# A change to a kernel

A Trainium2 kernel in Tile. Each change is traced through the code before it is run; then its result is given, and at the end why.

## The inputs

From the reference program:

~~~python
D_MODEL = 1024
BATCH = 1
SEQ = 256
DEPTH = 2
N_META = 16
NORM_EPS = 1e-6
ATTN_HEAD_DIM = 64
ATTN_HEADS = D_MODEL // ATTN_HEAD_DIM
ATTN_KV_HEADS = ATTN_HEADS // 8
ATTN_GROUPS = ATTN_HEADS // ATTN_KV_HEADS
ATTN_WIDTH = ATTN_HEADS * ATTN_HEAD_DIM
ATTN_KV_WIDTH = ATTN_KV_HEADS * ATTN_HEAD_DIM
ATTN_IN = 2 * ATTN_WIDTH + 2 * ATTN_KV_WIDTH
WINDOW = 128
ATTN_BLOCK = 128
DN_HEAD_DIM_K = 128
DN_HEAD_DIM_V = 128
DN_K_HEADS = D_MODEL // DN_HEAD_DIM_K
DN_V_HEADS = 2 * DN_K_HEADS
DN_KEY_WIDTH = DN_K_HEADS * DN_HEAD_DIM_K
DN_VALUE_WIDTH = DN_V_HEADS * DN_HEAD_DIM_V
DN_CONV = 4
DN_CHUNK = 64
DN_CONV_WIDTH = 2 * DN_KEY_WIDTH + DN_VALUE_WIDTH
DN_IN = DN_CONV_WIDTH + DN_VALUE_WIDTH + 2 * DN_V_HEADS
N_ATTN_LAYERS = (DEPTH + 1) // 2
N_DN_LAYERS = DEPTH // 2
DEPTH_2 = 1
BLOCK = 128
HEAD_DIM = 64
A_HEADS = D_MODEL // 256
A_V_DIM = 2 * HEAD_DIM
A_WIDTH = A_HEADS * A_V_DIM
B_HEADS = D_MODEL // 128
B_KV_HEADS = max(1, B_HEADS // 4)
EPS = 1e-6
def setup_inputs(seed=0):
    out = dict(first_inputs(seed))
    for name, value in second_inputs(seed + 1).items():
        if name != "x":
            out[name + "_2"] = value
    return out
def setup_inputs(seed=0):
    import zlib
    import numpy as np
    out = dict(_drawn_inputs(seed))
    spreads = {}
    factors = {'attn_norm_w': 8.0,
     'attn_q_norm_w': 8.0,
     'attn_k_norm_w': 8.0,
     'attn_sinks': 55.12,
     'dn_norm_w': 5.325,
     'dn_o_norm_w': 32.525,
     'norm_mix_2': 11.847,
     'lambda_q1_2': 200.0,
     'lambda_k1_2': 3.212,
     'lambda_q2_2': 21.84,
     'subln_gain_2': 200.0,
     'sink_logits_2': 64.0,
     'norm_ffn_2': 19.686,
     'norm_final_2': 23.005,
     'lambda_k2_2': 8.0}
    for name, (base, spread) in spreads.items():
        noise = np.random.default_rng([zlib.crc32(name.encode()), seed]).standard_normal(out[name].shape)
        drawn = base * np.exp(spread * noise) if base else spread * noise
        out[name] = __import__('jax').numpy.asarray(drawn.astype(out[name].dtype))
    for name, factor in factors.items():
        out[name] = (out[name] * factor).astype(out[name].dtype)
    return out
~~~

## The kernel

This version passes the check below. Parts that the changes do not touch are left out, as marked.

~~~python
import contextlib
import numpy as np
import concourse.bacc as bacc
import concourse.bass as bass
import concourse.tile as tile
from concourse import mybir
from concourse.bass_utils import run_bass_kernel_spmd
F32 = mybir.dt.float32
F32R = mybir.dt.float32r
AF = mybir.ActivationFunctionType
ALU = mybir.AluOpType
AX = mybir.AxisListType
D = 1024
KT = D // 128
NM = 16
S = 256
T = NM + S
# ... lines 18 to 24 left out
BIG = 1e30
# ... lines 26 to 28 left out
C_ATTN, C_DN, C_MIX, C_FFN = 0, 8, 16, 24
# ... lines 30 to 35 left out
class View:
# ... lines 37 to 58 left out
    def rearrange(self, *a, **k):
        return self._more(lambda x: x.rearrange(*a, **k))
    def bitcast(self, d):
        return View(self.tile, self.box, self.dims, self.steps + ((lambda x: x.bitcast(d)),), self.plain)
    def unsqueeze(self, d):
        return self._more(lambda x: x.unsqueeze(d))
# ... lines 65 to 105 left out
class Plan:
    def __init__(self, tc, sbuf, psum, slots):
        self.tc, self.nc, self.sbuf, self.psum, self.slots = tc, tc.nc, sbuf, psum, slots
        self.ops = []
# ... lines 110 to 116 left out
    def tile(self, shape, dtype=F32, tag=None, space="sbuf"):
        t = VTile(shape, dtype, tag, space, None)
        return View(t, tuple((0, s) for s in shape), tuple(range(len(shape))))
    def bank(self, tag):
        return self.tile([128, 512], F32, tag, "psum")
# ... lines 122 to 171 left out
    def mm(self, out, w, x, start=True, stop=True, after=(), n=None, fast=False, loose=False):
        m, n = out.parts, n or out.free
        passes = 1 if fast else 4
        kw = dict(start=start, stop=stop)
        if loose:
            kw["skip_group_check"] = True
        return self._rec("pe", "tensor", "matmul", (out, w, x), kw,
                         passes * max(m, n) / 2.4 + 3, [w, x], [out], after=after,
                         cols=passes * n * w.parts / 128)
# ... lines 181 to 186 left out
    def tr(self, out, src, ident):
        return self._rec("pe", "tensor", "transpose", (out, src, ident), {},
                         2 * max(out.free, src.parts) / 2.4 + 3, [src, ident], [out],
                         cols=2 * out.free * src.parts / 128)
    def act(self, out, src, func, bias=None, scale=None, accum=None, n=None, after=()):
        kw = dict(func=func)
        reads, writes = [src], [out]
        dur = 51 if isinstance(src, View) and src.tile.space == "psum" else 93
        if bias is not None:
            kw["bias"] = bias
            reads.append(bias)
            dur += 93 * isinstance(bias, View)
        if scale is not None:
            kw["scale"] = scale
            reads.append(scale)
            dur += 93 * isinstance(scale, View)
        if accum is not None:
            kw["accum_out"] = accum
            writes.append(accum)
            dur += 93
        return self._rec("act", "scalar", "activation", (out, src), kw,
                         dur + (n or out.free) / 1.2, reads, writes, table=TABLES.get(func), after=after)
# ... lines 209 to 214 left out
    def tt(self, out, a, b, op, n=None, eng="dve"):
        return self._dve("tensor_tensor", (out, a, b), dict(op=op), n or out.free, [a, b], [out], eng=eng)
# ... lines 217 to 233 left out
    def copy(self, out, a, n=None):
        return self._dve("tensor_copy", (out, a), {}, n or out.free, [a], [out], 2.0)
    def memset(self, out, v, eng="pool"):
        if eng == "pool":
            return self._rec("pool", "gpsimd", "memset", (out, v), {}, 100 + out.free / 0.96, [], [out])
        return self._rec("dve", "vector", "memset", (out, v), {}, 69 + out.free / 1.92, [], [out])
    def dma(self, out, src, nbytes, q="sync", slow=1.0, after=()):
        eng = {"sync": "sp", "scalar": "act", "gpsimd": "pool"}[q]
        dur = {"sp": 450.0, "act": 457.0, "pool": 1040.0}[eng]
        return self._rec(eng, q, "dma_start", (out, src), {}, dur, [src], [out],
                         xfer=slow * nbytes / 360.0, after=after)
# ... lines 245 to 381 left out
                            t.mem = pool.tile(list(t.shape), t.dtype, tag=t.tag, name=t.tag,
                                              bufs=self.slots[t.tag])
                r = o.emit()
                if TRACE is not None:
                    TRACE[getattr(getattr(r, "ins", r), "name", "?")] = (o, _)
# ... lines 387 to 393 stand in the diff
LAST = 4
TILED = {"b": 0, "d": 0}
RUSH = {}
WARM = 1
FIRST = 2
LEAD = 15
SHIFT = {"P": -10, "R": 10, "b": -20, "d": 60, "m": 60, "r": -20, "s": 40, "w": 20, "y": -40, "z": -30}
DVE_A = (0, 2, 4, 6)
# ... lines 402 to 404 left out
class Net:
# ... lines 406 to 413 left out
    def constants(self):
        p, a = self.p, self.a
        self.vec = self.const("vec", [128, N_VEC])
        p.dma(self.vec[:, 0:C_CONV], a["vec"][:, 0:C_CONV], 512 * C_CONV, "scalar")
        self.ident = self.const("ident", [128, 128])
        p.dma(self.ident, a["ident"], 65536, "gpsimd")
        p.dma(self.vec[:, C_CONV:], a["vec"][:, C_CONV:], 512 * (N_VEC - C_CONV), "gpsimd")
        self.pad = [self.const(f"pad{i}", [128, 256]) for i in range(4)]
        self.ones_d = self.const("ones_d", [128, 128])
        p.memset(self.ones_d, -0.5 / D)
        self.ones_h = self.const("ones_h", [128, 128])
        p.memset(self.ones_h, -0.5 / 128)
        self.eps = self.const("eps", [128, 4])
        p.memset(self.eps[:, 0:1], EPS)
# ... lines 428 to 434 stand in the diff
        p.memset(self.bd[64:128, 64:128], -0.5)
        for t in self.pad:
            p.memset(t, 0.0)
    def col(self, c):
        return self.vec[:, c:c + 1]
    def unit(self, src, n=1024):
# ... lines 441 to 444 left out
        for c in range(0, n, step):
            p.dma(raw[:, c:c + step], src[:, c:c + step], 512 * step)
# ... lines 447 to 468 left out
    def mm3(self, ps, wh, wl, xh, xl, first, last, after=(), loose=False):
        p = self.p
        f = p.mm(ps, wh, xh, first, False, fast=True, after=after, loose=loose)
        p.mm(ps, wh, xl, False, False, fast=True, loose=loose)
        p.mm(ps, wl, xh, False, last, fast=True, loose=loose)
        return f
    def project(self, src, x, t0=0, m=128, tag="mm", kt=KT):
        xh, xl = x
        cut = self.unit(src, kt * m)
        n = xh.box[2][1] - t0
        ps = self.p.bank(tag)[0:m, 0:n]
        for k in range(kt):
            self.mm3(ps, *cut(k * m, m), xh[:, k, t0:t0 + n], xl[:, k, t0:t0 + n],
# ... lines 482 to 515 left out
    def warm(self, func, after=()):
        self.p.act(self.p.tile([128, 4], F32, "sm")[:, 0:1], self.eps[:, 2:3], func, after=after)
    def rms(self, h, n, late=0, dve=(), tiled=False, bank="aux"):
        p = self.p
        ps = p.bank(bank)[:, 0:n]
# ... lines 521 to 537 left out
        if tiled:
            part = p.tile([128, T], F32, "sq")[:, 0:n]
            p.act(part, ps, AF.Copy, scale=-1.0)
# ... lines 541 to 543 left out
        rstd = p.tile([128, T], F32, "rstd")[:, 0:n]
        p.act(rstd, ps, AF.Abs_reciprocal_sqrt, scale=-2.0, bias=self.eps[:, 0:1])
        self.newton(rstd, ps, -0.5 * EPS, rstd)
        return rstd
    def rms_in(self, h, wcol, n=T, rush=0, **how):
# ... lines 549 to 552 left out
        for k in range(KT):
            p.act(xh[:, k, :], h[:, k, :], AF.Identity, scale=self.col(wcol + k))
            p.stt(xl[:, k, :], h[:, k, :], self.col(wcol + k), xh[:, k, :].bitcast(F32),
                  ALU.mult, ALU.subtract)
        rstd = self.rms(h, n, **how)
        p.late += rush
        return (xh, xl), rstd
# ... lines 560 to 574 left out
    def attention(self, h):
# ... lines 576 to 578 left out
        x, rstd = self.rms_in(h, C_ATTN, dve=DVE_A)
        def head_norm(ps, raw, ss):
            p.tt(raw, ps, rstd, ALU.mult)
# ... lines 582 to 585 left out
            p.act(ss, s, AF.Copy)
        kT = p.tile([128, T], F32, "c")
        kss = p.tile([128, T], F32, "c")
        kr = p.tile([128, T], F32, "c")
        head_norm(self.project(a["w_a"][:, 0], x), kT, kss)
# ... lines 591 to 612 stand in the diff
        qr = p.tile([128, 8, T], F32, "U")
        for g in range(2):
            gs = slice(4 * g, 4 * g + 4)
            for j in range(4 * g, 4 * g + 4):
                head_norm(self.project(a["w_a"][:, 2 + j], x), qT[:, j, :], qss[:, j, :])
            if g == 0:
                p.act(kr, kss, AF.Abs_reciprocal_sqrt, scale=-2.0 / 64, bias=self.eps[:, 0:1])
                p.ts(kss, kss, 1.0 / 64, ALU.mult)
                self.newton(kr, kss, -0.5 * EPS, kr)
                keys = p.stt(kT, kT, self.col(C_KN), kr, ALU.mult, ALU.mult)
                for e in range(2):
                    es, os_ = slice(64 * e, 64 * e + 64), slice(64 - 64 * e, 128 - 64 * e)
                    p.act(kh[es, e, :], kT[es], AF.Copy)
                    p.tt(kl[es, e, :], kT[es], kh[es, e, :].bitcast(F32), ALU.subtract)
                    for t in (kh, kl):
                        p.dma(t[os_, e, :], t[es, e, :], 64 * 4 * T, "gpsimd")
            p.act(qr[:, gs, :], qss[:, gs, :], AF.Abs_reciprocal_sqrt, scale=-2.0, bias=self.eps[:, 1:2])
            for j in range(4 * g, 4 * g + 4):
                self.newton(qr[:, j, :], qss[:, j, :], -32 * EPS, qr[:, j, :])
                p.stt(qT[:, j, :], qT[:, j, :], self.col(C_QN), qr[:, j, :], ALU.mult, ALU.mult)
# ... lines 633 to 637 left out
        def gate(j):
            half = p.tile([128, T], F32, "c")
            p.stt(half, self.project(a["w_a"][:, 10 + j], x), 0.5, rstd, ALU.mult, ALU.mult)
            p.act(sg[:, j, :], half, AF.Tanh)
            p.stt(sg[:, j, :], sg[:, j, :], 1.0, half, ALU.add, ALU.mult)
# ... lines 643 to 655 stand in the diff
            sm = p.tile([128, 4], F32, "sm")[:, 0:2]
            sink = self.vec[:, C_SINKM:C_SINKM + 2]
            wide = [128, 2, NM]
            p.red(m, t, ALU.max)
            p.tt(m, m, sink, ALU.max)
            p.tt(t, t, m.unsqueeze(2).to_broadcast(wide), ALU.subtract)
            p.tt(e0, sink, m, ALU.subtract)
            p.act(t, t, AF.Exp)
            p.act(e0, e0, AF.Exp)
            p.red(sm, t, ALU.add)
            p.tt(sm, sm, e0, ALU.add)
            p.recip(sm, sm)
            p.tt(t, t, sm.unsqueeze(2).to_broadcast(wide), ALU.mult)
# ... lines 669 to 680 stand in the diff
            p.dma(bias, a["bias_a"][:, j], 128 * 832 * 4, after=(keys,))
            m = p.tile([128, 4], F32, "sm")
            PP = p.tile([128, 2, 2, T], F32, "sys")
            wide = (144, T)
            for e in range(2):
                es = slice(64 * e, 64 * e + 64)
                os_ = slice(64 - 64 * e, 128 - 64 * e)
                q2 = p.tile([128, 256], F32R, "oh")
                p.act(q2[es], qT[es, j, NM:T], AF.Copy)
                p.tt(q2[os_], qT[es, j, NM:T], q2[es].bitcast(F32), ALU.subtract)
                sps, after = p.bank("aux"), ()
                for c0, w in ((0, 144), (144, T)):
                    q = q2[:, 0:128] if w == 144 else q2[:, 128:256]
                    p.mm(sps[:, c0:c0 + w], q, kh[:, e, 0:w], True, False, fast=True, after=after)
                    after = (p.mm(sps[:, c0:c0 + w], q, kl[:, e, 0:w], False, True, fast=True),)
                for b, c in enumerate((slice(0, 144), slice(144, 416))):
                    q = 2 * e + b
                    p.ttr(PP[:, e, b, 0:wide[b]], sps[:, c], bias[:, e, c], ALU.add, ALU.max,
# ... lines 699 to 701 left out
            pT = p.tile([128, 2, 384], F32, "M")
            pm = p.tile([128, 2, 2, NM], F32, "bv0")
            p.tt(pm, PP[:, :, :, 0:NM].rearrange("p e b k -> p b e k"),
                 sm.rearrange("p (e b) -> p b e", e=2).unsqueeze(3).to_broadcast([128, 2, 2, NM]),
                 ALU.mult, n=64)
            for e in range(2):
# ... lines 708 to 711 left out
                for i, (b, c0) in enumerate(((0, 16), (1, 16), (1, 144))):
                    p.tr(tps[:, i * 128:i * 128 + 128], PP[:, e, b, c0:c0 + 128], self.ident)
                p.act(pT[:, e, :], tps[:, 0:384], AF.Copy)
            tps = p.bank("aux")
            p.tr(tps[0:64, 0:128], pm.rearrange("p b e k -> p (b e k)"), self.ident)
            pM = self.pad[j % 2][:, 0:128]
            p.act(pM[0:64], tps[0:64, 0:128], AF.Copy)
            ops = p.bank("aux")
            first = p.mm(ops[:, 0:128], VM[:, 0, :], pM, True, False, loose=True)
            p.mm(ops[:, 128:256], VM[:, 1, :], pM, False, False, after=(first,), loose=True)
            with p.together():
                for i in range(2):
                    for e in range(2):
                        ec = slice(64 * e, 64 * e + 64)
                        p.mm(ops[ec, 128 * i:256], V[:, i, ec], pT[:, e, 256 * i:256 + 128 * i], False, i == 1, loose=True)
            p.act(osb[:, j, :], ops[:, 0:256], AF.Copy)
# ... lines 728 to 748 left out
    def deltanet(self, h):
        p, a = self.p, self.a
        keep = self.spill(h, T)
        mask = p.tile([128, 128], F32, "mask")
        p.dma(mask, a["mask"], 65536, "gpsimd")
        triu = p.tile([128, 128], F32, "mask")
        p.dma(triu, a["triu"], 65536, "gpsimd")
        x, rstd = self.rms_in(h, C_DN, tiled=TILED.get('b', True), rush=RUSH.get('b', 0))
        def conv(ps, ch, out, t0):
            n, t1 = T - t0, T - ps.box[1][1]
            cb = p.tile([128, T + 4], F32, "c")
            if t0 < 3:
                p.memset(cb[:, 0:3], 0.0)
            p.tt(cb[:, 3 + t1:3 + T], ps, rstd[:, t1:T], ALU.mult)
            acc = p.tile([128, T], F32, "c")[:, 0:n]
            tap = lambda i: self.col(C_CONV + 32 * i + ch)
            p.act(acc, cb[:, 3 + t0:3 + T], AF.Identity, scale=tap(3))
            for i in (2, 1, 0):
                p.stt(acc, cb[:, i + t0:i + T], tap(i), acc, ALU.mult, ALU.add)
            p.act(out, acc, AF.Silu)
        one = self.eps[:, 3:4]
        tok = lambda: p.tile([128, 2, 16], F32, "tok")
        tok0 = lambda: p.tile([16, 16], F32, "tok")
        def square_sums(src, group, t0):
            ps = p.bank("aux")
            for i, j in enumerate(group):
                sq = p.tile([128, T], F32, "sq")
                p.act(sq[:, t0:T], src[:, j, :], AF.Square)
                for n in range(2):
                    p.mm(ps[:, 4 * n + i:4 * n + i + 1], sq[:, NM + 128 * n:NM + 128 * n + 128], one)
                if t0 == 0:
                    p.mm(ps[0:NM, 8 + i:9 + i], sq[:, 0:NM], one)
            return ps
        def rsqrt_small(ss, c, shape, scale):
            r = p.tile(shape, F32, "tok")
            r2 = p.tile(shape, F32, "tok")
            p.act(r, ss, AF.Abs_reciprocal_sqrt, scale=-2.0, bias=c)
            p.tt(r2, r, r, ALU.mult)
            p.stt(r2, ss, scale, r2, ALU.add, ALU.mult)
            p.stt(r, r2, 1.5, r, ALU.add, ALU.mult)
            return r
        def by_head(r, n=None):
            if n is None:
                return r.unsqueeze(2).to_broadcast([16, 8, 2])
            return r[:, n, :].unsqueeze(2).to_broadcast([128, 8, 2])
        def heads2(t, n=None):
# ... lines 795 to 803 stand in the diff
        nbt, nbg = tok(), tok()
        gb = [p.tile([128, 8, T], F32, "U") for _ in range(2)]
        dec = [p.tile([128, 16, 128], F32, "U") for _ in range(2)]
        dec0 = p.tile([16, 16, NM], F32, "m0")
        kT = p.tile([128, 8, T], F32, "U")
        qT = p.tile([128, 8, S], F32, "U")
        ssk = p.tile([128, 2, 8], F32, "tok")
        ssk0 = p.tile([16, 8], F32, "tok")
        ssq = p.tile([128, 2, 8], F32, "tok")
        bsys = p.tile([128, 32], F32, "bsys")
        AT = [p.tile([128, 16, 128], F32, "U") for _ in range(2)]
        U = AT
        U0 = p.tile([128, 4, 128], F32, "u0")
        T64 = p.tile([128, 2, 16, 64], F32, "U")
        sz = [p.tile([128, 16, 128], F32, "U") for _ in range(2)]
        rt = p.tile([128, 2], F32, "tok")
# ... lines 820 to 827 stand in the diff
            return gb[h // 8][:, h % 8, c]
        def gates():
            w = p.tile([128, 1024], F32, "raw")[:, 0:256]
            p.dma(w, a["w_ba"], 131072)
            ps = p.bank("mm")[:, 0:T]
# ... lines 833 to 840 left out
            p.tt(rows, ps, rstd, ALU.mult)
            fold = p.tile([128, 32], F32, "fold")
            for q in range(4):
                rs = slice(32 * q, 32 * q + 32)
                p.copy(fold[rs], self.ident[rs, rs])
            ps = p.bank("aux")
# ... lines 847 to 857 stand in the diff
            y, u, ln, d = t3(), t3(), t3(), t3()
            bc = lambda c: self.vec[:, c:c + 16].unsqueeze(1).to_broadcast([128, 3, 16])
            p.tt(g, ba[:, :, 16:32], bc(C_DT), ALU.add, n=48)
            p.act(y, g, AF.Abs)
            p.act(y, y, AF.Exp, scale=-1.0)
# ... lines 863 to 869 left out
            p.ts(g, g, 0.0, ALU.max)
            p.tt(g, g, ln, ALU.add)
            ea = p.tile([128, 16], F32, "tok")
            p.act(ea, self.vec[:, C_ALOG:C_ALOG + 16], AF.Exp)
            p.stt(g, g, -1.0, ea.unsqueeze(1).to_broadcast([128, 3, 16]), ALU.mult, ALU.mult, n=48)
# ... lines 875 to 887 stand in the diff
            for i in range(2):
                src = scr_g[8 * i:8 * i + 8, :]
                p.dma(gb[i], View(src.tile, src.box, src.dims, src.steps + (
                    lambda x: x.unsqueeze(0).to_broadcast([128, 8, T]),), False), 128 * 8 * T * 4, "sync")
            p.act(eg, gc, AF.Exp)
            for i in range(2):
                hs = slice(8 * i, 8 * i + 8)
                p.tt(elg[:, hs], gb[i][:, :, 143], gc[:, 0, hs], ALU.subtract)
                p.tt(elg0[:, hs], gb[i][0:16, :, 15], gc0[:, hs], ALU.subtract)
                p.act(egl[:, hs], gb[i][:, :, 143], AF.Exp, n=8)
            p.act(elg, elg, AF.Exp)
            p.act(elg0, elg0, AF.Exp)
        def decays(i):
            n, hs = i // 4, range(4 * (i % 4), 4 * (i % 4) + 4)
            for h_ in hs:
                p.stt(dec[n][:, h_, :], gbh(h_, slice(NM + 128 * n, NM + 128 * n + 128)),
                      gc[:, n, h_:h_ + 1], mask, ALU.subtract, ALU.min)
            v = dec[n][:, hs[0]:hs[0] + 4, :]
            p.act(v, v, AF.Exp)
        def meta_decays():
            for i in range(2):
                hs = slice(8 * i, 8 * i + 8)
                p.tt(dec0[:, hs, :], gb[i][0:16, :, 0:NM],
                     gc0[:, hs].unsqueeze(2).to_broadcast([16, 8, NM]), ALU.subtract)
            p.tt(dec0, dec0, mask[0:16, 0:16].unsqueeze(1).to_broadcast([16, 16, NM]), ALU.min)
            p.act(dec0, dec0, AF.Exp)
        def key(j):
            conv(self.project(a["w_b"][:, j], x), 8 + j, kT[:, j, :], 0)
            if j % 4 == 3:
                gs = slice(j - 3, j + 1)
                ps = square_sums(kT, range(j - 3, j + 1), 0)
                p.act(ssk[:, :, gs], ps[:, 0:8].rearrange("p (n j) -> p n j", n=2), AF.Copy, n=8)
                p.act(ssk0[:, gs], ps[0:NM, 8:12], AF.Copy)
        def query(j):
            conv(self.project(a["w_b"][:, 8 + j], x, NM - 4), j, qT[:, j, :], NM)
            if j % 4 == 3:
                gs = slice(j - 3, j + 1)
                ps = square_sums(qT, range(j - 3, j + 1), NM)
                p.act(ssq[:, :, gs], ps[:, 0:8].rearrange("p (n j) -> p n j", n=2), AF.Copy, n=8)
            if j == 7:
                p.ts(ssq, ssq, 128 * EPS, ALU.mult, -64 * EPS * EPS, ALU.add)
# ... lines 929 to 943 stand in the diff
            for n in range(2):
                p.dma(bsys[64 * n:64 * n + 64], scr_b[n].rearrange("h (b c) -> (h b) c", c=32), 8192, "sync")
            p.ts(nbt, br, -1.0, ALU.mult)
            p.tt(nbg, eg, nbt, ALU.mult)
            p.tt(heads2(elg), heads2(elg), by_head(rk, 0), ALU.mult, n=16)
            p.tt(heads2(elg0), heads2(elg0), by_head(rk0), ALU.mult, n=16)
        def solve(sys, be, u, n, m):
            p.stt(sys, sys, -1.0, be.unsqueeze(1).to_broadcast([m, n, n]), ALU.mult, ALU.mult)
# ... lines 952 to 954 left out
            for s in range(n - 1):
                w = n - 1 - s
                tmp = p.tile([128, 256], F32, "tmp")[0:m, 0:(s + 1) * w].rearrange("p (i c) -> p i c", c=w)
                p.tt(tmp, u[:, 0:s + 1, s].unsqueeze(2).to_broadcast([m, s + 1, w]),
                     sys[:, s, s + 1:n].unsqueeze(1).to_broadcast([m, s + 1, w]), ALU.mult, n=(s + 1) * w)
                p.tt(u[:, 0:s + 1, s + 1:n], u[:, 0:s + 1, s + 1:n], tmp, ALU.add)
        def meta_system():
            rk, rk0 = done["rk"], done["rk0"]
            at0 = p.tile([16, 16, NM], F32, "m0")
            ps0 = p.bank("aux")
            for j in range(8):
                p.mm(ps0[0:16, 16 * j:16 * j + 16], kT[:, j, 0:NM], kT[:, j, 0:NM])
            p.tt(at0.rearrange("s (j e) c -> s j e c", e=2),
                 ps0[0:16, 0:128].rearrange("s (j c) -> s j c", c=16).unsqueeze(2).to_broadcast([16, 8, 2, 16]),
                 dec0.rearrange("s (j e) c -> s j e c", e=2), ALU.mult, n=256)
            p.tt(at0.rearrange("s (j e) c -> s j e c", e=2), at0.rearrange("s (j e) c -> s j e c", e=2),
                 rk0.unsqueeze(2).unsqueeze(3).to_broadcast([16, 8, 2, 16]), ALU.mult, n=256)
            scr_m = p.tile([16, 16, 16], F32, None, "dram")
            p.dma(scr_m.rearrange("h s c -> s h c"), at0, 16384, "sync", 8.0)
            sys0 = p.tile([16, 16, 16], F32, "m0")
            u0s = p.tile([16, 16, 16], F32, "m0")
            p.dma(sys0, scr_m, 16384, "sync")
            solve(sys0, brow[:, 0:NM], u0s, 16, 16)
            scr_n = p.tile([16, 16, 16], F32, None, "dram")
            p.copy(sys0, u0s.rearrange("p i c -> p c i"), n=256)
            p.dma(scr_n, sys0, 16384, "sync")
            for q in range(4):
                v = scr_n.rearrange("(g q) c i -> q c g i", q=4)[q]
                p.dma(U0[32 * q:32 * q + 16, :, 32 * q:32 * q + 16], v, 4096, "sync", 8.0)
        scr_a = p.tile([2, 16, 4, 32, 32], F32, None, "dram")
        def system(i):
            rk = done["rk"]
            n, j = i // 8, i % 8
            c = slice(NM + 128 * n, NM + 128 * n + 128)
            ps = p.bank("aux")[:, 0:128]
            p.mm(ps, kT[:, j, c], kT[:, j, c])
            p.stt(AT[n][:, 2 * j:2 * j + 2, :], ps.unsqueeze(1).to_broadcast([128, 2, 128]),
                  rk[:, n, j:j + 1], dec[n][:, 2 * j:2 * j + 2, :], ALU.mult, ALU.mult)
            if j == 7:
                for b in range(4):
                    q = slice(32 * b, 32 * b + 32)
                    p.dma(scr_a[n, :, b].rearrange("h s c -> s h c"), AT[n][q, :, q], 65536, "sync", 2.0)
        def inverses():
            sysb = p.tile([128, 32, 32], F32, "sys")
            us = p.tile([128, 32, 32], F32, "sys")
            p.dma(sysb, scr_a.rearrange("n h b s c -> (n h b) s c"), 524288, "sync")
            solve(sysb, bsys, us, 32, 128)
            scr_u = p.tile([2, 16, 4, 32, 32], F32, None, "dram")
            p.dma(scr_u.rearrange("n h b s c -> (n h b) s c"), us, 524288, "sync")
            ts_ = sysb
            p.copy(ts_, us.rearrange("p i c -> p c i"))
            scr_t = p.tile([2, 16, 4, 32, 32], F32, None, "dram")
            p.dma(scr_t.rearrange("n h b s c -> (n h b) s c"), ts_, 524288, "sync")
            p.memset(T64, 0.0)
            for n in range(2):
                for b in range(4):
                    q = slice(32 * b, 32 * b + 32)
                    p.dma(U[n][q, :, q], scr_u[n, :, b].rearrange("h s c -> s h c"), 65536, "sync", 2.0)
                    if b < 3:
                        o = slice(32, 64) if b == 1 else slice(0, 32)
                        p.dma(T64[q, n, :, o], scr_t[n, :, b].rearrange("h s c -> s h c"), 65536, "sync", 2.0)
        def weights(j):
            rk = done["rk"]
            for n in range(2):
                ps = p.bank("aux")[:, 0:128]
                p.mm(ps, kT[:, j, NM + 128 * n:NM + 128 * n + 128], qT[:, j, 128 * n:128 * n + 128])
                v = dec[n][:, 2 * j:2 * j + 2, :]
                p.stt(v, ps.unsqueeze(1).to_broadcast([128, 2, 128]), rk[:, n, j:j + 1], v,
                      ALU.mult, ALU.mult)
# ... lines 1024 to 1037 stand in the diff
        def values(j):
            bv = p.tile([128, 2, 2, 128], F32, "bv")
            bv0 = self.pad[2 + j % 2]
            for e in range(2):
                h_ = 2 * j + e
                vT = p.tile([128, T], F32, "c")
                conv(self.project(a["w_b"][:, 16 + h_], x), 16 + h_, vT, 0)
                ps = p.bank("aux")
                for n in range(2):
                    p.tr(ps[:, 128 * n:128 * n + 128], vT[:, NM + 128 * n:NM + 128 * n + 128], self.ident)
                p.tr(ps[0:NM, 256:384], vT[:, 0:NM], self.ident)
                for n in range(2):
                    p.act(bv[:, n, e, :], ps[:, 128 * n:128 * n + 128], AF.Copy, scale=bt[:, n, h_:h_ + 1])
                q = 32 * (h_ % 4)
                p.act(bv0[q:q + NM, 128 * e:128 * e + 128], ps[0:NM, 256:384], AF.Copy, scale=bt0[:, h_:h_ + 1])
            return bv, bv0
        def gate(g_):
            acc = [p.bank("mm") for _ in range(2)]
            for kk in range(0, KT, 2):
                cut = self.unit(a["w_bz"][:, g_, kk // 2])
                for k in (kk, kk + 1):
                    hi, lo = cut(512 * (k - kk), 512)
                    for n in range(2):
                        c = slice(NM + 128 * n, NM + 128 * n + 128)
# ... lines 1062 to 1064 left out
            for n in range(2):
                p.act(sz[n][:, 4 * g_:4 * g_ + 4, :].rearrange("p h d -> p (h d)"), acc[n], AF.Silu,
                      scale=rt[:, n:n + 1], n=512)
        def merge(n):
            X = p.tile([128, 16, 32], F32, "x1")
            for b in (0, 2):
                lo_, hi_ = slice(32 * b, 32 * b + 32), slice(32 * b + 32, 32 * b + 64)
                bk = p.bank("aux")
                with p.together():
                    for h_ in range(16):
                        p.mm(bk[hi_, 32 * h_:32 * h_ + 32], AT[n][lo_, h_, hi_], T64[lo_, n, h_, 0:32])
                p.tt(X[hi_], bk[hi_, :].rearrange("p (h i) -> p h i", i=32),
                     nbt[hi_, n, :].unsqueeze(2).to_broadcast([32, 16, 32]), ALU.mult, n=512)
                bk = p.bank("aux")
                with p.together():
                    for h_ in range(16):
                        p.mm(bk[lo_, 32 * h_:32 * h_ + 32], X[hi_, h_, :], U[n][hi_, h_, hi_])
                p.act(U[n][lo_, :, hi_], bk[lo_, :].rearrange("p (h i) -> p h i", i=32), AF.Copy, n=512)
                if b == 0:
                    bk = p.bank("aux")
                    with p.together():
                        for h_ in range(16):
                            p.mm(bk[hi_, 32 * h_:32 * h_ + 32], U[n][hi_, h_, hi_], X[hi_, h_, :])
                    p.act(T64[hi_, n, :, 0:32], bk[hi_, :].rearrange("p (h i) -> p h i", i=32), AF.Copy, n=512)
            lo_, hi_ = slice(0, 64), slice(64, 128)
            for g_ in range(2):
                hs = slice(8 * g_, 8 * g_ + 8)
                X2 = p.tile([128, 8, 64], F32, "M")
                bk = p.bank("aux")
                with p.together():
                    for i in range(8):
                        h_ = 8 * g_ + i
                        p.mm(bk[hi_, 64 * i:64 * i + 64], AT[n][lo_, h_, hi_], T64[lo_, n, h_, :])
# ... lines 1098 to 1100 left out
                with p.together():
                    for i in range(8):
                        h_ = 8 * g_ + i
                        p.mm(bk[lo_, 64 * i:64 * i + 64], X2[hi_, i, :], U[n][hi_, h_, hi_])
                p.act(U[n][lo_, hs, hi_], bk[lo_, :].rearrange("p (h i) -> p h i", i=64), AF.Copy, n=512)
        def heads(j, bv, bv0, ot, ss):
# ... lines 1107 to 1110 left out
            for n in range(2):
# ... lines 1112 to 1115 left out
                for e in range(2):
                    h_ = 2 * j + e
# ... lines 1118 to 1121 left out
                o1 = p.tile([128, 2, 128], F32, "o1")
                for e in range(2):
                    h_ = 2 * j + e
# ... lines 1125 to 1141 left out
                if n == 0:
# ... lines 1143 to 1145 left out
                    for e in range(2):
                        ec = slice(128 * e, 128 * e + 128)
                        h_ = 2 * j + e
# ... lines 1149 to 1151 left out
        def output(j):
# ... lines 1153 to 1159 left out
            g_ = j // 2
# ... lines 1161 to 1165 left out
            for i in range(4):
                for n in range(2):
                    v = sz[n][:, 4 * g_ + i, :]
# ... lines 1169 to 1171 left out
        steps = {"b": (1, gates), "d": (8, decays), "e": (1, meta_decays), "k": (8, key), "r": (1, key_norms), "x": (1, meta_system), "a": (16, system), "y": (1, inverses),
                 "q": (8, query), "w": (8, weights), "t": (8, tokens), "z": (4, gate), "m": (2, merge),
                 "s": (1, first_states), "v": (8, value), "h": (8, output)}
# ... lines 1175 to 1181 left out
        def lhs(k):
            ps = p.bank("aux")[:, 0:S]
            for n in range(2):
                p.tr(ps[:, 128 * n:128 * n + 128], sz[n][:, k, :], self.ident)
            xh = p.tile([128, S], F32R, "oh")
            xl = p.tile([128, S], F32R, "oh")
            p.act(xh, ps, AF.Identity, scale=self.col(C_ON))
# ... lines 1189 to 1192 left out
        for m, ps in enumerate(self.project_k(a["w_bo"], 16, lhs)):
            p.tt(hout[:, m, NM:T], ps, res[:, m, :], ALU.add)
        return hout
    def second_mixer(self, h):
        p, a = self.p, self.a
        keep = self.spill(h[:, :, NM:T], S)
        x, rstd = self.rms_in(h, C_MIX, tiled=TILED.get('c', True), rush=RUSH.get('c', 0))
        rq = rstd[:, NM:T]
        kh, kl = [[p.tile([128, w, 2, T], F32R, "U") for w in (4, 1)] for _ in range(2)]
        qs = [p.tile([128, 8, S], F32R, "U") for _ in range(2)]
        def key(i, t):
            k = p.tile([128, T], F32, "c")
            p.tt(k, self.project(a["w_c"][:, t], x), rstd, ALU.mult)
            g = i // 4
            for e in range(2):
                es = slice(64 * e, 64 * e + 64)
                hi, lo = kh[g][es, i % 4, e, :], kl[g][es, i % 4, e, :]
                p.act(hi, k[es], AF.Copy)
                p.tt(lo, k[es], hi.bitcast(F32), ALU.subtract)
            if i >= 3:
                for e in range(2):
                    es, os_ = slice(64 * e, 64 * e + 64), slice(64 - 64 * e, 128 - 64 * e)
                    for t_ in (kh[g], kl[g]):
                        p.dma(t_[os_, :, e, :], t_[es, :, e, :], 64 * 4 * T * t_.box[1][1], "gpsimd")
        for i in range(4):
            key(i, i)
        V = p.tile([128, 2, 5, 128], F32, "U")
        V0 = p.tile([128, 5, 128], F32, "ktok")
        p.memset(V0, 0.0)
        key(4, 8)
        for i, t in enumerate((4, 5, 6, 7, 9)):
            vT = p.tile([128, T], F32, "c")
            p.tt(vT, self.project(a["w_c"][:, t], x), rstd, ALU.mult)
            ps = p.bank("aux")
            for n, (t0, w) in enumerate(KEY_TILES):
# ... lines 1228 to 1242 stand in the diff
            for e in range(2):
                es, os_ = slice(64 * e, 64 * e + 64), slice(64 - 64 * e, 128 - 64 * e)
                p.act(qs[e][es, i, :], q[es], AF.Copy)
                p.tt(qs[e][os_, i, :], q[es], qs[e][es, i, :].bitcast(F32), ALU.subtract)
        lam = p.tile([128, 2, 64], F32, "c")
        es = p.tile([128, 4], F32, "sm")[:, 0:2]
# ... lines 1249 to 1251 left out
        p.red(es, lam, ALU.add)
        p.act(es, es, AF.Exp)
        p.stt(nl, es[:, 0:1], -1.0, es[:, 1:2], ALU.mult, ALU.add)
# ... lines 1255 to 1275 left out
        def turn(src, n, pT):
            ps = p.bank("aux")
            for i, (t0, w) in enumerate(KEY_TILES[:2]):
                p.tr(ps[:, 128 * i:128 * i + 128], src[:, t0:t0 + w], self.ident)
# ... lines 1280 to 1282 left out
        ss = p.tile([128, 4, S], F32, "M")
        r = p.tile([128, 4, S], F32, "M")
        for hd in range(HD):
            bias = p.tile([128, 2, T], F32, "M")
            p.dma(bias, a["bias_d"][:, :, hd], 128 * 2 * T * 4)
            pT = p.tile([128, 2, 2, 128], F32, "x1")
            ps0 = p.bank("aux")
            for n in range(2):
# ... lines 1291 to 1297 left out
                p.tr(ps0[0:NM, 128 * n:128 * n + 128], w[:, 0:NM], self.ident)
# ... lines 1299 to 1312 left out
        for j in range(4):
            bias = p.tile([128, 2, 2, T], F32, "M")
            p.dma(bias, a["bias_w"][:, j], 128 * 4 * T * 4)
            pT = [p.tile([128, 2, 2, 128], F32, "x1") for _ in range(2)]
            ps0 = p.bank("aux")
            for n in range(2):
# ... lines 1319 to 1321 left out
                pm = p.tile([128, 2, 2, NM], F32, "bv0")[:, 0]
# ... lines 1323 to 1332 left out
            with p.together():
                for i in range(2):
                    for e in range(2):
                        ec = slice(64 * e, 64 * e + 64)
# ... lines 1337 to 1346 left out
        p.act(r, ss, AF.Abs_reciprocal_sqrt, scale=-2.0)
# ... lines 1348 to 1367 left out
        for m, ps in enumerate(self.project_k(a["w_co"], 8, lambda k: (gh[:, k, :], gl[:, k, :]))):
            p.tt(hout[:, m, :], ps, res[:, m, :], ALU.add)
        return hout
    def ffn(self, h, out):
        p, a = self.p, self.a
        x, rstd = self.rms_in(h, C_FFN, S, tiled=TILED.get('d', True), bank=TILED.get('db','aux'), rush=RUSH.get('d', 0))
        self.roomy = ROOMY
        res = [[p.tile([128, 512], F32, t) for _ in range(2)] for t in ("bv", "sys")]
# ... lines 1376 to 1424 left out
            self.fin = p.tile([128, 8, 128], F32, "ktok").rearrange("p a b -> p (a b)")
# ... lines 1426 to 1436 left out
        p.act(r, v, AF.Abs_reciprocal_sqrt, scale=-2.0, bias=self.eps[:, 0:1])
# ... lines 1438 to 1456 left out
def shape_tables():
# ... lines 1458 to 1481 left out
    return dict(
        ident=np.eye(128, dtype=f), bias_a=np.ascontiguousarray(bias_a.astype(f).reshape(128, 2, 8, 416).transpose(0, 2, 1, 3)), bias_m=bias_m.astype(f),
        bias_d=np.ascontiguousarray(bias_d.astype(f)),
        bias_w=np.ascontiguousarray(bias_w.astype(f).reshape(128, 2, 2, 4, T).transpose(0, 3, 1, 2, 4)),
        mask=np.where(upper, f(BIG), f(-BIG)).astype(f), triu=upper.astype(f))
def layout(i):
# ... lines 1488 to 1529 left out
    ba, bb = i["w_branch_a_2"][0], pairs(i["w_branch_b_2"][0], 0, 8, 64)
# ... lines 1531 to 1562 left out
        with tc.tile_pool(name="sbuf", bufs=1) as sbuf, \
# ... lines 1564 to 1572 left out
~~~

## The check

Each version is built for the chip and then run in the instruction-level simulator with its race detector on. The run must end, and the outputs must be finite and agree with the reference within bounds. A version can fail by a data race, a semaphore race, a deadlock, NaN or inf, wrong values, a read of memory that it has not written, or a refusal by the build. The simulator fills memory that was never written with NaN and refuses most reads of bytes that still belong to an earlier tile. Tile gives a tile its slot at its first write; tiles of one tag take their slots in the order in which the code first writes them, while other ready work may be reordered; a deadlock over slots is found when the kernel is built.

## Change 1, to the kernel above

~~~diff
--- before.py
+++ after.py
@@ -387,7 +387,7 @@
 SLOTS = {
     "mm": 4, "aux": 4,
     "U": 11, "M": 3, "sys": 2, "raw": 3, "hi": 5, "lo": 5, "c": 8, "sq": 4, "rstd": 1, "sm": 8, "x1": 2,
-    "mask": 2, "tok": 26, "o1": 2, "row": 2, "t3": 6, "ba": 1, "m0": 3, "bsys": 1, "fold": 1,  "u0": 1, "tmp": 2, "bv": 2, "bv0": 2, "kt0": 1, "vm": 1, "w0": 1, "ktok": 1,
+    "mask": 2, "tok": 26, "o1": 2, "row": 2, "t3": 6, "ba": 1, "m0": 3, "bsys": 1, "fold": 1,  "u0": 1, "tmp": 2, "bv": 2, "bv0": 2, "kt0": 1, "vm": 1, "w0": 1, "elgq": 1, "ktok": 1,
     "S": 2, "vn": 2, "vs": 2, "r": 2, "oh": 4, "V0": 1, "lam": 4,
 }
 WEIGHTS = [0.69, 0.7, 0.7, 0.61]
@@ -428,7 +428,6 @@
         p.memset(self.eps[:, 1:2], 64 * EPS)
         p.memset(self.eps[:, 2:3], 1.0)
         p.memset(self.eps[:, 3:4], -0.5)
-        self.unity = self.eps[0:1, 2:3]
         self.bd = self.const("bd", [128, 128])
         p.memset(self.bd, 0.0)
         p.memset(self.bd[0:64, 0:64], -0.5)
@@ -591,22 +590,18 @@
         vT = p.tile([128, T], F32, "c")
         p.tt(vT, self.project(a["w_a"][:, 1], x), rstd, ALU.mult)
         V = p.tile([128, 3, 128], F32, "x1")
+        p.memset(V[:, 2, :], 0.0)
         vps = p.bank("aux")
         for i, (t0, n) in enumerate(KEY_TILES):
             p.tr(vps[0:n, i * 128:(i + 1) * 128], vT[:, t0:t0 + n], self.ident)
         p.act(V[:, 0:2, :], vps[:, 0:256], AF.Copy)
         p.act(V[0:NM, 2, :], vps[0:NM, 256:384], AF.Copy)
-        sel = p.tile([16, 4, 64], F32, "c")
-        p.memset(sel, 0.0)
         VM = p.tile([128, 2, 128], F32, "vm")
         p.memset(VM, 0.0)
         for b in range(2):
-            mps = p.bank("aux")
             for e in range(2):
-                q = 2 * b + e
-                p.copy(sel[:, q, 32 * b + 16 * e:32 * b + 16 * e + 16], self.ident[0:16, 0:16])
-                p.mm(mps[0:64, 64 * e:64 * e + 64], sel[:, q, :], V[0:NM, 2, 64 * e:64 * e + 64])
-            p.act(VM[0:64, b, :], mps[0:64, 0:128], AF.Copy)
+                q, ec = 32 * b + 16 * e, slice(64 * e, 64 * e + 64)
+                p.dma(VM[q:q + NM, b, ec], V[0:NM, 2, ec], 4096, "gpsimd")
         qT = p.tile([128, 8, T], F32, "U")
         qss = p.tile([128, 8, T], F32, "U")
         kh, kl = [p.tile([128, 2, T], F32R, "bv") for _ in range(2)]
@@ -643,13 +638,14 @@
         def meta():
             biasm = p.tile([128, 2, NM], F32, "c")
             p.dma(biasm, a["bias_m"], 16384, "gpsimd", after=(keys,))
-            qm = p.tile([128, 8, NM], F32, "c")
-            p.copy(qm, qT[:, :, 0:NM])
             t = p.tile([128, 2, NM], F32, "c")
             for e in range(2):
                 es = slice(64 * e, 64 * e + 64)
+                qm = p.tile([128, 8, NM], F32, "c")
+                p.memset(qm, 0.0)
+                p.copy(qm[es], qT[es, :, 0:NM])
                 sps = p.bank("aux")[:, 0:NM]
-                p.mm(sps, qm[es].rearrange("p j t -> p (j t)"), kT[es, 0:NM])
+                p.mm(sps, qm.rearrange("p j t -> p (j t)"), kT[:, 0:NM])
                 p.tt(t[:, e, :], sps, biasm[:, e, :], ALU.add)
             m = p.tile([128, 4], F32, "sm")[:, 0:2]
             e0 = p.tile([128, 4], F32, "sm")[:, 0:2]
@@ -669,12 +665,13 @@
             pps = p.bank("aux")
             for e in range(2):
                 p.tr(pps[0:NM, 128 * e:128 * e + 128], t[:, e, :], self.ident)
-            pm = p.tile([NM, 256], F32, "x1")
-            p.act(pm, pps[0:NM, 0:256], AF.Copy)
+            pm = p.tile([128, 256], F32, "x1")
+            p.memset(pm, 0.0)
+            p.act(pm[0:NM], pps[0:NM, 0:256], AF.Copy)
             ops = p.bank("aux")
             for e in range(2):
                 ec = slice(64 * e, 64 * e + 64)
-                p.mm(ops[ec, 0:128], V[0:NM, 2, ec], pm[:, 128 * e:128 * e + 128])
+                p.mm(ops[ec, 0:128], V[:, 2, ec], pm[:, 128 * e:128 * e + 128])
             p.act(om, ops[:, 0:128], AF.Copy)
         def pair(j):
             bias = p.tile([128, 2, 416], F32, "M")
@@ -795,9 +792,8 @@
             v = t if n is None else t[:, n, :]
             return v.rearrange("p (j e) -> p j e", e=2)
         row = lambda: p.tile([16, T], F32, "row")
-        id16 = self.ident[0:16, 0:16]
         beta, g = [p.tile([128, 3, 16], F32, "t3") for _ in range(2)]
-        bt, bt0, gt, gt0 = beta[:, 0:2, :], beta[0:NM, 2, :], g[:, 0:2, :], g[0:NM, 2, :]
+        bt, bt0, gt = beta[:, 0:2, :], beta[0:NM, 2, :], g[:, 0:2, :]
         gc, gc0, gr, brow = tok(), tok0(), row(), row()
         eg, elg, elg0 = tok(), p.tile([128, 16], F32, "tok"), tok0()
         egl = p.tile([128, 16], F32, "tok")
@@ -820,8 +816,7 @@
         ktok = p.tile([128, 8, 128], F32, "ktok")
         kt0 = p.tile([128, 4, 128], F32, "kt0")
         W0 = p.tile([128, 4, 128], F32, "w0")
-        for t in (U0, kt0):
-            p.memset(t, 0.0)
+        p.memset(U0, 0.0)
         xh, xl = x
         done = {}
         def gbh(h, c):
@@ -847,11 +842,11 @@
             for t, (t0, w) in enumerate(KEY_TILES):
                 p.mm(ps[0:w, 32 * t:32 * t + 32], rows[:, t0:t0 + w], fold)
                 if t < 2:
-                    p.mm(ps[:, 96 + t:97 + t], rstd[0:1, t0:t0 + w], self.unity)
+                    p.tr(ps[:, 128 + 128 * t:256 + 128 * t], rstd[:, t0:t0 + w], self.ident)
             t3 = lambda: p.tile([128, 3, 16], F32, "t3")
             ba = p.tile([128, 3, 32], F32, "ba")
             p.memset(ba, 0.0)
-            p.act(rt, ps[:, 96:98], AF.Copy)
+            p.act(rt.unsqueeze(2), ps[:, 128:384].rearrange("p (t c) -> p t c", t=2)[:, :, 0:1], AF.Copy, n=2)
             p.act(ba[:, 0:2, :].rearrange("p n h -> p (n h)"), ps[:, 0:64], AF.Copy, n=64)
             p.act(ba[0:NM, 2, :], ps[0:NM, 64:96], AF.Copy)
             p.act(beta, ba[:, :, 0:16], AF.Sigmoid, n=48)
@@ -875,13 +870,13 @@
             ps = p.bank("aux")
             for n in range(2):
                 p.mm(ps[:, 16 * n:16 * n + 16], triu, gt[:, n, :])
-            p.mm(ps[0:16, 32:48], triu[0:16, 0:16], gt0)
+            p.mm(ps[0:16, 32:48], triu[:, 0:16], g[:, 2, :])
             p.act(gc.rearrange("p n h -> p (n h)"), ps[:, 0:32], AF.Copy, n=32)
             p.act(gc0, ps[0:16, 32:48], AF.Copy)
             ps = p.bank("aux")
             for n in range(2):
                 p.mm(ps[0:16, NM + 128 * n:NM + 128 * n + 128], gt[:, n, :], triu)
-            p.mm(ps[0:16, 0:NM], gt0, triu[0:16, 0:16])
+            p.mm(ps[0:16, 0:NM], g[:, 2, :], triu[:, 0:16])
             p.act(gr, ps[0:16, 0:T], AF.Copy)
             scr_g = p.tile([16, T], F32, None, "dram")
             p.dma(scr_g, gr, 17408, "sync")
@@ -929,15 +924,17 @@
         def key_norms():
             done["rk"] = rk = rsqrt_small(ssk, self.eps[:, 0:1], [128, 2, 8], -0.5 * EPS)
             done["rk0"] = rk0 = rsqrt_small(ssk0, self.eps[0:NM, 0:1], [16, 8], -0.5 * EPS)
-            br, br0 = tok(), tok0()
+            br, br0 = tok(), p.tile([128, 16], F32, "tok")
+            p.memset(br0, 0.0)
             for n in range(2):
                 p.tt(heads2(br, n), heads2(bt, n), by_head(rk, n), ALU.mult, n=16)
-            p.tt(heads2(br0), heads2(bt0), by_head(rk0), ALU.mult, n=16)
+            p.tt(heads2(br0[0:NM]), heads2(bt0), by_head(rk0), ALU.mult, n=16)
             ps = p.bank("aux")
             for n in range(2):
                 p.tr(ps[0:16, NM + 128 * n:NM + 128 * n + 128], br[:, n, :], self.ident)
-            p.tr(ps[0:16, 0:NM], br0, id16)
-            p.act(brow, ps[0:16, 0:T], AF.Copy)
+            p.tr(ps[0:16, T:T + 128], br0, self.ident)
+            p.act(brow[:, NM:T], ps[0:16, NM:T], AF.Copy)
+            p.act(brow[:, 0:NM], ps[0:16, T:T + NM], AF.Copy)
             scr_b = p.tile([2, 16, 128], F32, None, "dram")
             for n in range(2):
                 p.dma(scr_b[n], brow[:, NM + 128 * n:NM + 128 * n + 128], 8192, "sync")
@@ -1024,14 +1021,21 @@
         def tokens(j):
             ps = p.bank("aux")
             p.tr(ps[:, 0:128], kT[:, j, NM:NM + 128], self.ident)
-            p.tr(ps[0:NM, 128:256], kT[:, j, 0:NM], self.ident)
             p.act(ktok[:, j, :], ps[:, 0:128], AF.Copy)
+        def first_states():
+            kx = p.tile([128, 4, 4, 32], F32, "M")
+            p.memset(kx, 0.0)
             for e in range(2):
-                h_ = 2 * j + e
-                q = 32 * (h_ % 4)
-                p.act(kt0[q:q + NM, j // 2, :], ps[0:NM, 128:256], AF.Copy, scale=elg0[:, h_:h_ + 1])
-        def first_states():
+                p.copy(kx.rearrange("p g (i e) c -> p g i e c", e=2)[:, :, :, e, 0:NM],
+                       kT[:, :, 0:NM].rearrange("p (g i) c -> p g i c", i=2), n=128)
+            elgq = p.tile([128, 4], F32, "elgq")
+            p.memset(elgq, 0.0)
+            for q in range(4):
+                p.copy(elgq[32 * q:32 * q + NM], elg0.rearrange("p (g q) -> p q g", q=4)[:, q, :], n=4)
             for g_ in range(4):
+                ps = p.bank("aux")[:, 0:128]
+                p.tr(ps, kx[:, g_].rearrange("p q c -> p (q c)"), self.ident)
+                p.act(kt0[:, g_, :], ps, AF.Copy, scale=elgq[:, g_:g_ + 1])
                 ps = p.bank("aux")[:, 0:128]
                 p.mm(ps, U0[:, g_, :], kt0[:, g_, :])
                 p.act(W0[:, g_, :], ps, AF.Copy)
@@ -1228,15 +1232,11 @@
                 p.tr(ps[0:w, 128 * n:128 * n + 128], vT[:, t0:t0 + w], self.ident)
             p.act(V[:, :, i, :], ps[:, 0:256].rearrange("p (n d) -> p n d", n=2), AF.Copy)
             p.act(V0[0:NM, i, :], ps[0:NM, 256:384], AF.Copy)
-        sel = p.tile([16, 2, 32], F32, "c")
-        p.memset(sel, 0.0)
         VM = p.tile([128, 2, 128], F32, "vm")[:, 0]
         p.memset(VM, 0.0)
-        mps = p.bank("aux")
         for e in range(2):
-            p.copy(sel[:, e, 16 * e:16 * e + 16], self.ident[0:16, 0:16])
-            p.mm(mps[0:32, 64 * e:64 * e + 64], sel[:, e, :], V0[0:NM, 4, 64 * e:64 * e + 64])
-        p.act(VM[0:32], mps[0:32, 0:128], AF.Copy)
+            ec = slice(64 * e, 64 * e + 64)
+            p.dma(VM[16 * e:16 * e + NM, ec], V0[0:NM, 4, ec], 4096, "gpsimd")
         for i in range(8):
             q = p.tile([128, T], F32, "c")[:, 0:S]
             p.stt(q, self.project(a["w_c"][:, 10 + i], x, NM), 0.125, rq, ALU.mult, ALU.mult)
~~~

### Trace

1. Hunks, in order.
- SLOTS: new tag `elgq`, one slot.
- constants: `self.unity` goes.
- attention V/VM: V[:,2,:] is zeroed. `sel`, two `aux` banks and four matmuls give way to four gpsimd DMAs into VM.
- meta(): `qm` is a zeroed `c` tile per e, contraction over 128 partitions. `pm` becomes [128,256] in `x1`, zeroed, and V is read over 128 rows.
- deltanet setup: `id16`, `gt0` and the memset of kt0 go.
- gates: rstd is transposed into bank columns 128:384. Meta cumulative sums contract over 128 rows of g[:,2,:].
- key_norms: br0 is [128,16] in `tok`. Its transpose goes to columns 272:400, and brow is written in two parts.
- tokens/first_states: kt0 is now built from kx (tag `M`) and elgq.
- second_mixer: VM through two gpsimd DMAs.

2. VM in attention. The old matmul put V[0:16,2,64e:64e+64] at rows 32b+16e. The new q is 0, 16 (b=0) and 32, 48 (b=1), columns `ec`, the same places. Starts at 16 and 48 would be suspect for a compute engine, but these are DMAs, and each steps partitions only in dim 0. The bytes are 16*64*4 = 4096. The memset of VM and the DMAs touch the same tile, so Tile orders them by semaphore; sharing the Pool queue is not what orders them. The source rows 0:16 are written by `p.act(V[0:NM, 2, :], ...)` recorded earlier.

3. V rows 16:128 of block 2: are they written before meta() reads `V[:, 2, ec]`? `p.memset(V[:, 2, :], 0.0)` covers them, and the later act overwrites rows 0:16 only. pm is zeroed on all rows before its act. Products beyond row 15 are 0*0. pm is 1024 bytes against 2048 for X in the same tag. V and pm are the two `x1` tiles of attention in printed code, as before.

4. qm. For e=0, rows 64:128 are zero and kT there is a finite other half, since kT is written over 128 partitions by head_norm and `keys`. The sum equals the old K=64 one. For e=1 the halves swap. Shapes: stationary [128,128], moving [128,16], output [128,16]. Could `c` run out? Held are kT, biasm, t and two qm, five of 8; even if kss and kr were still held it is seven. No cycle arises from these.

5. gates, rstd. KEY_TILES begins (16,128), (144,128), with (0,16) third, as the slices 16+128n and the [0:NM] uses show. The transpose of rstd[:,16:144] lands in 128:256, that of rstd[:,144:272] in 256:384. Column 0 of each is rstd[0, token], what the old K=1 product with 1.0 gave. Are rows 1:127 of rstd written? It multiplies a 128-row ps in `p.tt(rows, ps, rstd, ...)`, so yes. The small matmuls in 0:96 are each start-and-stop, so bits cleared by a neighbour cost nothing: the Trainium skill's PSUM page says bits are cleared, not data. The copy reads [128,2,1] at stride 128 and rt.unsqueeze(2) matches.

6. g[:,2,:] on rows 16:128. `p.memset(ba, 0.0)` followed by the full-width tt with bc(C_DT) makes these finite though not zero. The weight triu[:,0:16] must then be zero there. `triu=upper` is the mask of the inclusive running sum over 128 tokens; rows 16 and up in columns below 16 lie under the diagonal, hence 0. The definition of `upper` is in left-out lines, but its use as running-sum weight fixes that region. Both new matmuls therefore give the K=16 sums. Softplus lines 863 to 869 are left out; the printed neighbours work on all 128 rows with n=48.

7. key_norms. The transpose of br0 writes ps[0:16,272:400], within 512 columns. Wanted columns are 272:288, copied to brow[:,0:16]; brow[:,16:272] comes from the two other transposes. All 272 columns are covered. Rows 16:128 of br0 are zeroed, so nothing unwritten enters. The tile is 64 bytes per partition in a 128-byte tag, and the number of `tok` tiles is unchanged.

8. kt0. Head 4g+q must hold key j = 2g+q//2 in rows 32q..32q+15. kx splits q=2i+e and takes kT at j=2g+i, both e. Trips: g=0,q=0 gives j=0; g=1,q=3 gives j=3; g=3,q=3 gives j=7. Transposing [128 d, (q c)] gives rows 32q+c. elgq[32q+r,g] = elg0[r,4g+q], the old scale. The elgq copies start at 0, 32, 64 and 96, with one SBUF input. Rows 32q+16..31 are zero times zero. Does dropping the kt0 memset leave holes? `p.act(kt0[:, g_, :], ps, ...)` writes all 128 rows for each g, right before the product with U0.

9. Is elg0 already multiplied by rk0? The step order is in left-out lines. first_states needs U0, filled by meta_system, which reads done["rk"] from key_norms, so key_norms is recorded before it.

10. Lifetimes. kT (tag U) is now read in first_states too. The printed deltanet U tiles are gb 2, dec 2, kT, qT, AT 2, T64, sz 2: eleven, against 11 slots. If the input pair x also sits in U, that is 13, but gb's two slots come free after decays and meta_decays. This still leaves enough. kx in `M` is 2048 bytes beside slots of 4352, three of them; X2 in merge frees each time. The left-out step order prevents a full count.

11. Space: elgq holds 16 bytes per partition. The total cannot be formed from printed lines; growth is tiny, and no other tag's maximum rises.

12. second_mixer. V0[0:NM,4,ec] goes to VM rows 16e, columns 64e, as `sel` did. VM is zeroed first over all rows. The removed `sel` frees a `c` slot and one bank. Its source is written by act at i=4, and Tile orders the DMA after it.

13. Removed names. No printed line still reads `unity`, `id16`, `gt0` or `mps`. Left-out lines cannot be checked.

14. Weighing: values match in every rewritten product, padding rows are zeroed or meet zero weights, and no PSUM bank is overfilled. The riskiest new access is the 128-row read of kt0 without its memset, closed by `p.act(kt0[:, g_, :], ps, AF.Copy, scale=elgq[:, g_:g_ + 1])`. What remains is slot pressure on U, and unseen lines. The forecast is a pass.

Verdict before the run: it passes the check (chance of passing: 86 in 100).

### Result

The version passed the check. It also gave the right result on a Trainium2 chip.

## Why change 1 passed

A near version read memory that it had not written, or went out of bounds:

~~~text
RuntimeError: Attempt to read data for sbuf tensor elgq_2948 (id: 508) accessed memory that's partially uninitialized
~~~

From that version to this one:

~~~diff
--- before.py
+++ after.py
@@ -1030,4 +1030,5 @@
                        kT[:, :, 0:NM].rearrange("p (g i) c -> p g i c", i=2), n=128)
             elgq = p.tile([128, 4], F32, "elgq")
+            p.memset(elgq, 0.0)
             for q in range(4):
                 p.copy(elgq[32 * q:32 * q + NM], elg0.rearrange("p (g q) -> p q g", q=4)[:, q, :], n=4)
~~~

The easiest place to break is `elgq`, the per-partition scale in `p.act(kt0[:, g_, :], ps, AF.Copy, scale=elgq[:, g_:g_ + 1])`. That instruction reads all 128 partitions. The four copies write `elgq[32 * q:32 * q + NM]`, which is rows 32q to 32q+15, 64 rows in all. The other 64 get their value only from `p.memset(elgq, 0.0)`. The near version lacks exactly that line, and its message names the tile as "partially uninitialized". The deciding rule, that every byte of an activation's scale operand must have been written, comes from the check and that message.

That `ps` is zero in the same rows does not excuse the read: the scale is fetched anyway, and zero times NaN is NaN. With the memset the padding of `kt0` is 0 times 0. The activation then fills every row of `kt0[:, g_, :]` before the matmul with `U0`, which replaces the removed memset of `kt0`. Of the other widened operands, `V[:, 2, :]`, `pm`, `qm`, `br0` and `kx` are covered in the same way by memsets, `g[:, 2, :]` by the memset of `ba`, from which it is computed, and `rstd` and `kT` by writes over all 128 partitions. What stale bytes in `elgq` would do on the chip was not run; a stale NaN or inf would likely reach `W0`.

The trace in hindsight. The forecast was right. Step 8 decided it: it maps the scale rows to 32q+r, calls the padding rows "zero times zero", and shows that the activation writes all rows of `kt0`. It relies on the zeroed `elgq` without quoting `p.memset(elgq, 0.0)`, and step 14 names `kt0` as the riskiest read, although the near version broke at the scale. Steps 6, 9, 10 and 13 rested partly on left-out lines: the definition of `upper`, the step order, the slot count for `U`, and unseen uses of the removed names. The pass settles that these doubts cause no failure in the check, and the chip run gave the right result.

To carry over. When a change widens an instruction to all 128 partitions over a sparsely filled layout, check each operand for a write to every partition, the `[P, 1]` scale included. A zero in the data operand does not cover an unwritten scale.
